# A change to a kernel

A Trainium2 kernel in raw Bass. Each change is traced through the code before it is run; then its result is given, and at the end why.

## The inputs

From the reference program:

~~~python
D_MODEL = 1024
BATCH = 1
SEQ = 256
DEPTH = 2
RET_WIDTH = D_MODEL // 2
RET_HEAD_DIM = 64
RET_HEADS = RET_WIDTH // RET_HEAD_DIM
DIFF_WIDTH = D_MODEL - RET_WIDTH
DIFF_HEAD_DIM = 64
DIFF_V_DIM = 2 * DIFF_HEAD_DIM
DIFF_HEADS = DIFF_WIDTH // DIFF_V_DIM
MIX_WIDTH = RET_WIDTH + DIFF_WIDTH
D_IN_PROJ = 4 * RET_WIDTH + 3 * DIFF_WIDTH
D_FF = -(-8 * D_MODEL // (3 * 256)) * 256
CHUNK = 128
Q_BLOCK = 128
EPS = 1e-6
MIX_WIDTH_2 = D_MODEL
GROUP_WIDTH = MIX_WIDTH_2 // 4
MIX_HEAD_DIM = 64
MIX_HEADS = MIX_WIDTH_2 // MIX_HEAD_DIM
SC_WIDTH = GROUP_WIDTH
SC_KERNEL = 3
MLA_HEADS = 4
MLA_NOPE = 64
MLA_ROPE = 32
MLA_V = GROUP_WIDTH // MLA_HEADS
MLA_Q_RANK = 256
MLA_KV_RANK = 128
ROPE_THETA = 10000.0
CF_WIDTH = GROUP_WIDTH
CF_KERNEL = 31
SWA_Q_HEADS = 4
SWA_KV_HEADS = 2
SWA_HEAD_DIM = GROUP_WIDTH // SWA_Q_HEADS
WINDOW = 128
PEER_HEADS = 8
PEER_NKEYS = 128
PEER_EXPERTS = PEER_NKEYS * PEER_NKEYS
PEER_QDIM = 256
PEER_HALF = PEER_QDIM // 2
PEER_TOPK = 16
def setup_inputs(seed=0):
    out = dict(first_inputs(seed))
    for name, value in second_inputs(seed + 1).items():
        if name != "x":
            out[name + "_2"] = value
    return out
def setup_inputs(seed=0):
    import zlib
    import numpy as np
    out = dict(_drawn_inputs(seed))
    spreads = {}
    factors = {'ret_norm_g': 3.207,
     'dq_norm_g': 3.043,
     'dk_norm_g': 2.896,
     'diff_norm_g': 2.78,
     'mla_q_norm_2': 8.0,
     'mla_kv_norm_2': 7.001,
     'cf_dw_b_2': 4.803,
     'cf_ln_g_2': 7.205,
     'cf_ln_b_2': 6.94,
     'swa_sinks_2': 8.0,
     'mix_norm_g_2': 4.957}
    for name, (base, spread) in spreads.items():
        noise = np.random.default_rng([zlib.crc32(name.encode()), seed]).standard_normal(out[name].shape)
        drawn = base * np.exp(spread * noise) if base else spread * noise
        out[name] = __import__('jax').numpy.asarray(drawn.astype(out[name].dtype))
    for name, factor in factors.items():
        out[name] = (out[name] * factor).astype(out[name].dtype)
    return out
~~~

## The kernel

This version passes the check below. Parts that the changes do not touch are left out, as marked.

~~~python
from contextlib import ExitStack
import numpy as np
import concourse.bass as bass
from concourse import mybir
F32 = mybir.dt.float32
F32R = mybir.dt.float32r
BF16 = mybir.dt.bfloat16
U32 = mybir.dt.uint32
I32 = mybir.dt.int32
ALU = mybir.AluOpType
ACT = mybir.ActivationFunctionType
AX_X = mybir.AxisListType.X
P = 128
DEPTH = 2
SEQ = 256
D = 1024
TT = SEQ // P
DT = D // P
CH = 1024
D_FF = 2816
FF_BLOCKS = D_FF // P
# ... lines 22 to 25 left out
REPLACED = -3.0e38
PI = 3.14159250
RH = 8
DH = 4
AH = 4
QK = 96
# ... lines 32 to 37 left out
N1_MIX = 8 + 5 * 4
N1 = N1_MIX + 8 + 3 * FF_BLOCKS
N2_MIX = 13 + 4 + 1
N2 = N2_MIX + 8 + 16
RAW1, PAIR1 = 3, 6
RAW2, PAIR2 = 4, 4
DVE_LOW = range(8, 22)
SC, MLA, CF, SW = range(4)
EARLY = 3
AHEAD = 2
ROT = 4
# ... lines 49 to 56 left out
BATCH_ROWS = [range(n, n + BATCH) for n in range(0, ROWS - SINGLES, BATCH)] + [range(n, n + 1) for n in range(ROWS - SINGLES, ROWS)]
# ... lines 58 to 71 left out
def spans(fields):
    out, at = {}, 0
    for k, n in fields.items():
        out[k] = (at, at + n)
        at += n
# ... lines 77 to 101 stand in the diff
def plan2():
    p = [(f"xT{i}", "dve", 0) for i in range(4)]
# ... lines 104 to 121 left out
def two_blocks_kernel(nc, x_in, pos_in, stream, col1, row1, col2, row2, small2, sub2, inv_in, table, out):
# ... lines 123 to 126 left out
    with ExitStack() as ctx:
        def sb(name, shape, dt=F32):
            return ctx.enter_context(nc.sbuf_tensor(name, shape, dt))
        def sem(name):
            return ctx.enter_context(nc.semaphore(name))
# ... lines 132 to 134 left out
        ident = sb("ident", [P, P])
        iota_k = sb("iota_k", [P, NK])
        rel = sb("rel", [P, 3 * P])
        after = sb("after", [P, 3 * P])
        before = sb("before", [P, 3 * P])
# ... lines 140 to 151 left out
        eps1 = sb("eps1", [P, 1])
# ... lines 153 to 161 left out
        with ExitStack() as until_rows:
            def split_sb(name, shape):
                return until_rows.enter_context(nc.sbuf_tensor(name, shape, F32R))
            w_split = split_sb("w_split", [P, 2 * RING, CH])
            hT_hi = split_sb("hT_hi", [P, DT, SEQ])
# ... lines 167 to 173 left out
        used = [0]
        def carve(*shape):
            n = int(np.prod(shape))
            a = arena[:, used[0]:used[0] + n]
            used[0] += n
            assert used[0] <= ARENA, used[0]
            if len(shape) == 1:
                return a
            names = "abcd"[:len(shape)]
            return a.rearrange(f"p ({' '.join(names)}) -> p {' '.join(names)}", **dict(zip(names[1:], shape[1:])))
        used[0] = ARENA - 2 * 512
        hid = carve(2, SEQ)
        gated_hid = carve(2, SEQ)
# ... lines 187 to 212 stand in the diff
        negmax = st1[:, 104:120].rearrange("p (k m) -> p k m", m=2)
        sums = st1[:, 120:136].rearrange("p (k m) -> p k m", m=2)
        rsum = st1[:, 136:152].rearrange("p (k m) -> p k m", m=2)
        rowmax = st1[:, 152:168].rearrange("p (k m) -> p k m", m=2)
        dece = st1[:, 168:184]
# ... lines 218 to 224 stand in the diff
        mix2 = carve(TT, D)
        hpre = mix2
# ... lines 227 to 246 left out
        used[0] = HALF
# ... lines 248 to 258 left out
        used[0] = queries_from
        arena_rows = [carve(PAIR_ROW) for _ in range(4)]
        pqT = carve(2, 2, SEQ)
        used[0] = routing_from
# ... lines 263 to 285 left out
        slots = arena_rows + [spare_row, norm_row] + [late_rows[k] for k in (2, 3, 1, 4)] + [late_rows[k] for k in (0, 5, 6, 7)] + [sub_row]
# ... lines 287 to 314 left out
        ps = ctx.enter_context(nc.psum_tensor("ps", [P, 8, 512], F32))
        FF_BANK = 6
        acc = [ps[:, i, :] for i in range(4)]
# ... lines 318 to 330 left out
        w_ready = [sem(f"w_ready{i}") for i in range(max(RAW1, RAW2))]
        first = sem("layer_first")
# ... lines 333 to 338 left out
        w_used = sem("w_used")
        xhi_ready = sem("xhi_ready")
# ... lines 341 to 361 stand in the diff
        negmax_ready = sem("negmax_ready")
        exp_ready = sem("exp_ready")
# ... lines 364 to 381 left out
        diag_ready = sem("diag_ready")
        row_used = sem("row_used")
# ... lines 384 to 397 stand in the diff
            return bank(banks, name)
        def after_emptied(eng, banks, name):
            who, n = banks.nth[name]
            eng.wait_ge(emptied[who], n)
        class Steps:
            def __init__(self, eng, s):
                self.eng, self.s, self.n = eng, s, 0
            def __call__(self, ins):
                ins.then_inc(self.s, 1)
                self.n += 1
            def settle(self):
                self.eng.wait_ge(self.s, self.n)
# ... lines 410 to 422 left out
        def _(sp):
            def load(c, slot):
                sp.dma_start(raw[:, slot, :], stream[c]).then_inc(w_ready[slot], 16)
# ... lines 426 to 493 left out
        def _(pe):
# ... lines 495 to 503 left out
                def take(self):
                    self.made(self.c)
                    slot = pair_of(self.c, self.slots, self.narrow)
                    self.c += 1
                    return w_hi[slot], w_lo[slot]
                def mm(self, o, lhsT, rhs, start, stop, signal=None):
                    ins = nc.tensor.matmul(o, lhsT, rhs, start=start, stop=stop)
                    if signal is not None:
                        ins.then_inc(signal, 1)
                    elif self.owed:
                        ins.then_inc(w_used, self.owed)
                        self.owed = 0
                    return ins
                def mm3(self, o, a, b, start, stop, signal=None):
                    self.mm(o, a[0], b[0], start, False)
                    self.mm(o, a[0], b[1], False, False)
                    return self.mm(o, a[1], b[0], False, stop, signal)
            def part(pair, *at):
                return tuple(x[at] for x in pair)
# ... lines 523 to 549 left out
            def token_group(w, outs, signal):
                for c in range(DT // 2):
                    ww = [x.rearrange("p (d c) -> p d c", d=2) for x in w.take()]
                    w.rows(2 * c)
                    for t in range(TT):
                        for k in range(2):
                            d = 2 * c + k
                            end = d == DT - 1
                            w.mm3(outs[t], part(hT, ALL, d, slice(t * P, (t + 1) * P)), part(ww, ALL, k), d == 0, end,
                                  signal if end else None)
                    w.owed += 1
            def hidden_blocks(w, n, ups, unroll, at_bank):
# ... lines 562 to 577 left out
                def way_out(at, i, parity, u, owed, start, stop):
                    ww = chunk(at, i)
                    pe.wait_ge(hidw_ready, i * unroll + (u + 1))
                    w.owed += owed
                    for t in range(TT):
                        for c in range(2):
                            end = t == TT - 1 and c == 1
                            w.mm3(acc[2 * t + c], (hidw_hi[:, parity, t * P:(t + 1) * P], hidw_lo[:, parity, t * P:(t + 1) * P]),
                                  part(ww, ALL, slice(c * 512, (c + 1) * 512)), start, stop,
                                  out_full if stop and c == 1 else w_used if end else None)
# ... lines 588 to 601 left out
                w.c += n * per
            def block1():
# ... lines 604 to 615 stand in the diff
                    for s in range(TT):
                        w.mm(b[:, s * SEQ:(s + 1) * SEQ], rqkT[r, 4 + h // 2, s * P:(s + 1) * P],
                             rqkT[r, h // 2, :], True, True, bank_full if s else None)
                def ret_out(h):
                    after_emptied(pe, B, f"S{h}")
                    for t in range(TT):
                        for s in range(TT):
                            end = h == RH - 1 and t == TT - 1 and s == TT - 1
# ... lines 624 to 627 left out
                after_emptied(pe, B, "rv1")
                for h in range(RH):
# ... lines 630 to 673 stand in the diff
                B = banks2
                w = Stream(PAIR2, N2_NARROW, lambda c: low_part_made(pe, c))
# ... lines 676 to 685 left out
                ww = [x[:, 0:DT * 32].rearrange("p (d c) -> p d c", d=DT) for x in w.take()]
                for d in range(DT):
                    end = d == DT - 1
# ... lines 689 to 698 left out
                ins.then_inc(bank_full, 1)
# ... lines 700 to 857 left out
        def _(pool):
# ... lines 859 to 890 left out
            def low_part(c, at, raws, pairs, narrow):
                pool.wait_ge(hi_ready, c + 1)
                if at >= pairs:
                    pool.wait_ge(w_used, c - at + used_before(at, pairs, narrow))
# ... lines 895 to 897 left out
            def split_layer(n, raws, pairs, pause, between):
# ... lines 899 to 906 left out
                    between()
# ... lines 908 to 932 stand in the diff
                def turned(x, n):
                    return x.unsqueeze(2).broadcast_to([P, TT, n, 16])
# ... lines 935 to 956 left out
            def fetch_rows():
                for c in range(2 * HEADS_FIRST - 2):
                    query_low_part(c // 2, c % 2)
                for n in range(ROWS):
# ... lines 961 to 972 left out
                    if n == FREE_SLOTS:
                        pool.wait_ge(w_used, N2_NARROW - 2)
                    if n == ALL_SLOTS_FROM:
                        pool.wait_ge(w_used, N2)
# ... lines 977 to 979 left out
                    pool.indirect_dma_start(
                        out=slots[slot_of[n]], out_offset=None, in_=table,
# ... lines 982 to 988 stand in the diff
                enter_layer(pool, "pool", l + (1 + DEPTH))
# ... lines 990 to 997 left out
        def _(act):
            A = nc.scalar.activation
            def root(n, std, ms, scale, eps):
                if n is not None:
                    act.wait_ge(ms_ready, n)
                A(std, ms, ACT.Sqrt, bias=eps[:, 0:1], scale=scale).then_inc(std_ready, 1)
            class Split:
                def __init__(self, raws, pairs, head, narrow):
                    self.raws, self.pairs, self.head, self.narrow, self.c = raws, pairs, head, narrow, 0
                def one(self, c, i=0, step=0):
                    slot = c % self.raws
                    act.wait_ge(w_ready[slot], i * (16 * step // self.raws) + 16 * (c // self.raws + 1))
                    if c >= self.pairs:
                        act.wait_ge(w_used, i * step + used_before(c, self.pairs, self.narrow))
                    A(w_hi[pair_of(c, self.pairs, self.narrow)], raw[:, slot, :], ACT.Copy).then_inc(hi_ready, 1)
                def upto(self, n):
                    n = min(n + AHEAD, self.head)
                    for c in range(self.c, n):
                        self.one(c)
                    self.c = max(self.c, n)
            def filled(B, w, name):
                w.upto(B.chunks[name])
                return take_bank(act, B, name)
            def empty_transposed(B, w, name, scale):
                for i in range(4):
                    b = filled(B, w, f"{name}{i}")
                    if scale is None:
                        ins = A(hT_hi[:, 2 * i:2 * i + 2, :], b.rearrange("p (k t) -> p k t", k=2), ACT.Copy)
                    else:
                        for k in range(2):
# ... lines 1028 to 1033 stand in the diff
            def hidden(w, base, n, ups, unroll, func, at_bank):
                per = ups + 1
                def one(i, u, free, ahead):
# ... lines 1037 to 1041 left out
                    A(hid[:, u % 2, :], ps[:, at_bank + u % 2, 0:SEQ], func).then_inc(hid_ready, 1)
# ... lines 1043 to 1050 left out
            def block1():
# ... lines 1052 to 1055 left out
                w.upto(0)
                act.wait_ge(par_ready, 32)
                empty_transposed(B, w, "xT", col1_sb[:, 0:DT])
# ... lines 1059 to 1080 stand in the diff
                    for m in range(2):
# ... lines 1082 to 1104 stand in the diff
                hidden(w, base, FF_BLOCKS, 2, 2, ACT.Silu, FF_BANK)
            def block2():
# ... lines 1107 to 1113 left out
                for t in range(TT):
                    b = filled(B, w, f"m{t}")
                    for k, (a, z) in enumerate(((0, 256), (256, 384))):
                        A(sq2[:, t * 512 + a:t * 512 + z], b[:, a:z], ACT.Square, scale=(z - a) ** -0.5,
                          accum_out=ss_m[:, 2 * t + k:2 * t + k + 1]).then_inc(act_step, 1)
                    A(mtok[:, t, :], b, ACT.Copy).then_inc(emptied["act"], 1)
# ... lines 1120 to 1122 left out
                A(krf, b[0:32, 0:SEQ], ACT.Copy).then_inc(emptied["act"], 1)
# ... lines 1124 to 1130 left out
                ins.then_inc(emptied["act"], 1)
# ... lines 1132 to 1135 left out
                def exps(k):
                    act.wait_ge(negmax_ready, k + 1)
                    for t in range(TT):
                        n = (t + 1) * P
                        ins = A(prob2[:, k % 4, t, 0:n], prob2[:, k % 4, t, 0:n], ACT.Exp, bias=negmax2[:, k, t:t + 1],
                                accum_out=sums2[:, k, t:t + 1])
                    if k < AH:
                        ins = A(esink[:, k, :], negmax2[:, k, :], ACT.Exp, bias=sinks[:, k:k + 1])
                    ins.then_inc(exp_ready, 1)
# ... lines 1145 to 1165 left out
                def mix_high(name, g):
                    b = take_bank(act, B, name)
                    for k in range(2):
                        f = 2 * g + k
                        ins = A(hT_hi[:, f, :], b[:, k * SEQ:(k + 1) * SEQ], ACT.Copy, scale=col("mix_g")[:, f:f + 1])
                    ins.then_inc(xhi_ready, 1)
# ... lines 1172 to 1248 left out
        def _(dve):
# ... lines 1250 to 1289 left out
                step.settle()
                dve.sem_inc(angles_ready, 1)
# ... lines 1292 to 1299 stand in the diff
                        if scale is None:
                            f = slice(2 * i, 2 * i + 2)
# ... lines 1302 to 1309 left out
                        ins.then_inc(emptied["dve"], 1)
            def gated(i, unroll, u, base, ups, value, gate, free):
                s = u % 2
                dve.wait_ge(hid_ready, i * unroll + (u + 1))
                if free:
                    first = isinstance(i, int) and i == 0 and u < 2
                    dve.wait_ge(w_used, base + u - 1 if first else i * (unroll * (ups + 1)) + (base + (ups + 1) * (u - 1) + ups))
# ... lines 1317 to 1326 left out
            def over(x, n):
                return x.unsqueeze(2).broadcast_to([P, x.shape[1], n])
            def under(x, g):
                return x.unsqueeze(1).broadcast_to([P, g, x.shape[1]])
            def grouped(x, g):
                return x.rearrange("p (g c) -> p g c", g=g)
            def slice_of(t):
                return slice(P - t * P, P - t * P + SEQ)
            def norm_x(step, n):
# ... lines 1336 to 1341 left out
                for t in range(TT):
                    V.tensor_scalar(xn[:, t, :], x_res[:, t, :], rstd_x[:, t:t + 1], None,
                                    ALU.mult).then_inc(rows_ready, 1)
            def block1(l):
                B = banks1
                step = Steps(dve, dve_step)
                empty_transposed = Transposed()
# ... lines 1349 to 1360 left out
                empty_transposed(B, "xT", col1_sb[:, 0:DT])
                dve.wait_ge(lame_ready, 1)
# ... lines 1363 to 1407 stand in the diff
                    if h >= 2:
# ... lines 1409 to 1413 left out
                    ins.then_inc(emptied["dve"], 1)
                    after_emptied(dve, B, f"sc{k}")
                    V.tensor_scalar(negmax[:, k, :], rowmax[:, k, :], -1.0, None, ALU.mult).then_inc(negmax_ready, 1)
                def difference(h):
                    dve.wait_ge(exp_ready, 2 * h + 2)
                    one, two = 2 * h, 2 * h + 1
                    step(V.reciprocal(rsum[:, one:two + 1, :], sums[:, one:two + 1, :]))
# ... lines 1421 to 1459 stand in the diff
                        x = x_res[:, t, c * 512:(c + 1) * 512]
                        step(V.tensor_tensor(x, x, acc[2 * t + c], ALU.add))
# ... lines 1462 to 1471 left out
                for t in range(TT):
                    dve.wait_ge(out_full, LAST_SUMS - TT + t + 1)
# ... lines 1474 to 1477 left out
            def layer_norm(step, n, full, dst, g, b, stats, mean_var, std, rstd, signal):
                half = lambda c: slice(c * 512, (c + 1) * 512)
                for count, banks in full:
                    dve.wait_ge(out_full, count)
# ... lines 1482 to 1827 left out
def _feature_chunk(w, c):
    return w[:, c:c + P].reshape(DT, P, P).transpose(1, 0, 2).reshape(P, CH)
def _token_chunks(w, c):
    x = w[:, c:c + 512].reshape(DT // 2, 2, P, 512).transpose(0, 2, 1, 3)
    return [x[i].reshape(P, CH) for i in range(DT // 2)]
def _woven(ups, downs):
    out = list(ups[0])
    for j in range(len(downs)):
        if j + 1 < len(ups):
            out += ups[j + 1]
# ... lines 1838 to 1848 stand in the diff
def _stream2(w_in, w_out, w_q):
    at = dict(scb=0, scc=256, sch=512, cq=768, cfa=1184, cfg=1440, swq=1696, swk=1952, swv=2080)
    q = w_in[:, at["swq"]:at["swk"]].reshape(D, AH, 64)[:, [0, 2, 1, 3]].reshape(D, 256)
# ... lines 1852 to 1859 left out
    halves = [_token_chunks(w_out, c) for c in (0, 512)]
# ... lines 1861 to 1907 left out
~~~

## The check

Each version is built for the chip and then run in the instruction-level simulator with its race detector on. The run must end, and the outputs must be finite and agree with the reference within bounds. A version can fail by a data race, a semaphore race, a deadlock, NaN or inf, wrong values, a read of memory that it has not written, or a refusal by the build. The simulator fills memory that was never written with NaN and refuses most reads of bytes that still belong to an earlier tile. The race detector takes semaphore waits and drains, with what follows from them, as order. Queue order serves between TensorE's matmuls and transposes, except in the row-tile case below; on another engine it does not order a compute instruction's write after an earlier compute instruction's read, whatever the distance. It also counts as data races, when nothing orders them, two engines on one PSUM bank and 32-partition quadrant, reads included; two matmuls from different row tiles of one tiling mode into one bank and quadrant; and two Pool instructions in which different Q7 cores both read or both write the same 16 partitions, the cores being counted from each operand's start partition. A wait on an engine's compute instruction covers its earlier compute instructions. Most reads of SBUF or PSUM bytes last written under another tensor's name are refused, padding included.

## Change 1, to the kernel above

~~~diff
--- before.py
+++ after.py
@@ -77,25 +77,33 @@
     return out, at
 class Banks:
     def __init__(self, plan):
-        self.plan = [(name, who) for name, who, _ in plan]
-        self.index = {name: i for i, (name, _, _) in enumerate(plan)}
-        self.nth = {}
-        self.chunks = {}
-        count, chunks = {}, 0
-        for name, who, n in plan:
-            count[who] = count.get(who, 0) + 1
+        self.index, self.slot, self.held, self.nth, self.chunks = {}, {}, {}, {}, {}
+        count, chunks, latest = {}, 0, {}
+        for at, (name, who, n) in enumerate(plan):
             chunks += n
-            self.nth[name] = (who, count[who])
+            if name is None:
+                continue
+            if isinstance(who, str):
+                count[who] = count.get(who, 0) + 1
+                self.index[name] = len(self.index)
+                self.nth[name] = (who, count[who])
+            else:
+                self.nth[name] = who
+            self.slot[name] = at % ROT
+            self.held[name] = latest.get(at % ROT)
+            latest[at % ROT] = name
             self.chunks[name] = chunks
 def plan1():
     p = [(f"xT{i}", "dve", 0) for i in range(4)]
-    p += [(f"qk{i}", "act", 2) for i in range(4)]
-    p += [(f"{g}{t}", who, 4 * (t == 0)) for g, who in (("dq", "dve"), ("dk", "dve"), ("rv", "act"), ("dv", "act"),
-                                                        ("rg", "act")) for t in range(TT)]
+    p += [("qk0", "act", 8 + 2), ("qk1", "act", 2), ("qk2", "act", 2)]
+    p += [("dT0", "act", 0), ("dT1", "act", 0), ("qk3", "act", 2)]
+    p += [(f"sc{k}", "dve", 0) for k in range(4)]
+    p += [("rv0", "act", 4), ("rv1", "act", 0), ("dT2", "act", 0), ("dT3", "act", 0), ("rg0", "act", 4), ("rg1", "act", 0)]
+    p += [(f"sc{k}", "dve", 0) for k in range(4, 2 * DH)]
+    p += [("dv0", "act", 4), ("dv1", "act", 0)]
     p += [(f"S{h}", "dve", 0) for h in range(RH)]
-    p += [(f"dT{h}", "act", 0) for h in range(DH)]
-    p += [(f"sc{k}", "dve", 0) for k in range(2 * DH)]
-    p += [(f"aT{h}", "act", 0) for h in range(DH)]
+    p += [("aT0", "act", 0), ("aT1", "act", 0), ("do0", ("rows", 2 * TT), 0), ("do1", ("rows", 2 * TT), 0)]
+    p += [("aT2", "act", 0), ("aT3", "act", 0), (None, None, 0), (None, None, 0)]
     p += [(f"mT{i}", "dve", 0) for i in range(4)]
     p += [(f"fT{i}", "dve", 8 * (i == 0)) for i in range(4)]
     return Banks(p)
@@ -187,26 +195,27 @@
         used[0] = 0
         xn = carve(TT, D)
         rqkT = carve(8, SEQ)
-        ret = rqkT[:, 0:4, :].rearrange("p k t -> p (k t)").rearrange("p (t c) -> p t c", t=TT)
         rv = carve(TT, 512)
         rgate = carve(TT, 512)
         dqk = carve(TT, 2, 512)
         dv = carve(TT, 512)
-        decay_flat = carve(RH * 3 * P)
-        decay = decay_flat.rearrange("p (h c) -> p h c", h=RH)
-        dqkT = decay_flat[:, 0:DH * 2 * SEQ].rearrange("p (h k t) -> p h k t", h=DH, k=2)
-        ret_sq = decay_flat[:, DH * 2 * SEQ:DH * 2 * SEQ + TT * 512].rearrange("p (t c) -> p t c", t=TT)
+        decay = carve(RH, 3 * P)
         scm = carve(2, TT, SEQ)
-        attnT = scm
+        ret_sq = scm.rearrange("p k s t -> p (k s t)").rearrange("p (t c) -> p t c", t=TT)
+        falling = scm.rearrange("p k s t -> p (k s t)").rearrange("p (h c) -> p h c", h=RH)
         prob = carve(4, 2, SEQ)
-        sq = prob[:, 0:2].rearrange("p k m c -> p k (m c)")
-        attn = carve(4, SEQ)
+        sq = prob.rearrange("p k m c -> p k (m c)")
+        attn_first = carve(4, SEQ)
+        attn_last = dqk[:, 0].rearrange("p k c -> p (k c)").rearrange("p (n c) -> p n c", n=4)
         mix = xn
-        st1 = carve(456)
+        def attn(h, t):
+            return (attn_first if h < 2 else attn_last)[:, TT * (h % 2) + t, :]
+        st1 = carve(464)
         ss_x, std_x, rstd_x = st1[:, 0:2], st1[:, 2:4], st1[:, 4:6]
         ss_r, std_r, rstd_r = (st1[:, 256 + 16 * k:272 + 16 * k].rearrange("p (t g) -> p t g", t=TT) for k in range(3))
         ss_d, std_d, rstd_d = (st1[:, 304 + 8 * k:312 + 8 * k].rearrange("p (t g) -> p t g", t=TT) for k in range(3))
         gd = st1[:, 328:456]
+        ndec = st1[:, 456:464]
         ss_g = st1[:, 8:40].rearrange("p (t b g) -> p t b g", t=TT, b=2)
         std_g = st1[:, 40:72].rearrange("p (t b g) -> p t b g", t=TT, b=2)
         rstd_g = st1[:, 72:104].rearrange("p (t b g) -> p t b g", t=TT, b=2)
@@ -218,7 +227,9 @@
         lam_s, lam_e, lam = st1[:, 184:186], st1[:, 186:188], st1[:, 188:189]
         lam_d = st1[:, 189:190]
         gq = st1[:, 192:256]
-        used1, used[0] = used[0], 0
+        dqkT = carve(DH, 2, SEQ)
+        attnT = carve(2, TT, SEQ)
+        used[0] = 0
         HALF = 9500
         st2 = carve(328)
         routing_from = used[0]
@@ -341,21 +352,22 @@
         gate_step = sem("gate_step")
         bank_full = sem("bank_full")
         emptied = dict(act=sem("act_emptied"), dve=sem("dve_emptied"))
+        dqk_full = sem("dqk_full")
+        rgate_ready = sem("rgate_ready")
+        squared = sem("squared")
         dve_step = sem("dve_step")
         act_step = sem("act_step")
         ms_ready = sem("ms_ready")
         std_ready = sem("std_ready")
         rows_ready = sem("rows_ready")
+        emptied["rows"] = rows_ready
         dec_ready = sem("dec_ready")
         dist_ready = sem("dist_ready")
         decay_ready = sem("decay_ready")
         lam_ready = sem("lam_ready")
         lame_ready = sem("lame_ready")
         out_full = sem("out_full")
-        ret_copied = sem("ret_copied")
         pool_step = sem("pool_step")
-        retsq_ready = sem("retsq_ready")
-        rstd_ready = sem("rstd_ready")
         mixnorm_ready = sem("mixnorm_ready")
         retmix_ready = sem("retmix_ready")
         dqk_ready = sem("dqk_ready")
@@ -384,14 +396,12 @@
         tile_ready = sem("tile_ready")
         last = sem("layer_last")
         banks1, banks2 = plan1(), plan2()
-        assert [4 + banks1.index[f"fT{i}"] % ROT for i in range(2)] == [FF_BANK, FF_BANK + 1]
+        assert [4 + banks1.slot[f"fT{i}"] for i in range(2)] == [FF_BANK, FF_BANK + 1]
         def bank(banks, name):
-            return ps[:, 4 + banks.index[name] % ROT, :]
+            return ps[:, 4 + banks.slot[name], :]
         def open_bank(pe, banks, name):
-            i = banks.index[name]
-            if i >= ROT:
-                who, n = banks.nth[banks.plan[i - ROT][0]]
-                pe.wait_ge(emptied[who], n)
+            if banks.held[name] is not None:
+                after_emptied(pe, banks, banks.held[name])
             return bank(banks, name)
         def take_bank(eng, banks, name):
             eng.wait_ge(bank_full, banks.index[name] + 1)
@@ -604,12 +614,44 @@
                 B = banks1
                 w = Stream(PAIR1, N1, lambda c: pe.wait_ge(lo_ready, c + 1))
                 transpose_rows(w, B, "xT", xn, 0)
-                for i in range(4):
+                for k in range(2):
+                    token_group(w, [acc[2 * k + t] for t in range(TT)], dqk_full)
+                def features(i):
                     b = open_bank(pe, B, f"qk{i}")
                     for k in range(2):
                         feature_block(w, b[:, k * SEQ:(k + 1) * SEQ], bank_full if k else None)
-                for g in ("dq", "dk", "rv", "dv", "rg"):
+                def tokens(g):
                     token_group(w, [open_bank(pe, B, f"{g}{t}") for t in range(TT)], bank_full)
+                def turned(h):
+                    b = open_bank(pe, B, f"dT{h}")
+                    for k in range(2):
+                        for t in range(TT):
+                            ins = nc.tensor.transpose(b[:, k * SEQ + t * P:k * SEQ + (t + 1) * P],
+                                                      dqk[:, t, k, h * P:(h + 1) * P], ident[:])
+                    ins.then_inc(bank_full, 1)
+                def diff_scores(k):
+                    h, m = k // 2, k % 2
+                    b = open_bank(pe, B, f"sc{k}")
+                    after_emptied(pe, B, f"dT{h}")
+                    r = slice(64 * m, 64 * m + 64)
+                    for t in range(TT):
+                        w.mm(b[:, t * SEQ:(t + 1) * SEQ], dqkT[r, h, 0, t * P:(t + 1) * P], dqkT[r, h, 1, :],
+                             True, True, bank_full if t else None)
+                for i in range(3):
+                    features(i)
+                pe.wait_ge(dqk_ready, 1)
+                for h in range(2):
+                    turned(h)
+                features(3)
+                for k in range(4):
+                    diff_scores(k)
+                tokens("rv")
+                for h in range(2, DH):
+                    turned(h)
+                tokens("rg")
+                for k in range(4, 2 * DH):
+                    diff_scores(k)
+                tokens("dv")
                 def ret_scores(h):
                     b = open_bank(pe, B, f"S{h}")
                     r = slice(64 * (h % 2), 64 * (h % 2) + 64)
@@ -630,44 +672,62 @@
                     if h + 1 < RH:
                         ret_scores(h + 1)
                     ret_out(h)
-                pe.wait_ge(dqk_ready, 1)
-                for h in range(DH):
-                    b = open_bank(pe, B, f"dT{h}")
-                    for k in range(2):
-                        for t in range(TT):
-                            ins = nc.tensor.transpose(b[:, k * SEQ + t * P:k * SEQ + (t + 1) * P],
-                                                      dqk[:, t, k, h * P:(h + 1) * P], ident[:])
-                    ins.then_inc(bank_full, 1)
-                for k in range(2 * DH):
-                    h, m = k // 2, k % 2
-                    b = open_bank(pe, B, f"sc{k}")
-                    after_emptied(pe, B, f"dT{h}")
-                    r = slice(64 * m, 64 * m + 64)
-                    for t in range(TT):
-                        w.mm(b[:, t * SEQ:(t + 1) * SEQ], dqkT[r, h, 0, t * P:(t + 1) * P], dqkT[r, h, 1, :],
-                             True, True, bank_full if t else None)
-                def diff_out(h):
-                    after_emptied(pe, B, f"aT{h}")
-                    for t in range(TT):
-                        for s in range(TT):
-                            end = h == DH - 1 and t == TT - 1 and s == TT - 1
-                            w.mm(acc[2 + t][:, h * P:(h + 1) * P], attnT[:, h % 2, s, t * P:(t + 1) * P],
-                                 dv[:, s, h * P:(h + 1) * P], s == 0, s == TT - 1, out_full if end else None)
-                for h in range(DH):
+                def attn_turned(h):
                     b = open_bank(pe, B, f"aT{h}")
                     pe.wait_ge(attn_ready, TT * (h + 1))
                     for s in range(TT):
                         for t in range(TT):
                             ins = nc.tensor.transpose(b[:, s * SEQ + t * P:s * SEQ + (t + 1) * P],
-                                                      attn[:, (TT * h + t) % 4, s * P:(s + 1) * P], ident[:])
+                                                      attn(h, t)[:, s * P:(s + 1) * P], ident[:])
                     ins.then_inc(bank_full, 1)
-                    if h >= 1:
-                        diff_out(h - 1)
-                diff_out(DH - 1)
-                pe.wait_ge(retmix_ready, TT)
-                transpose_rows(w, B, "mT", mix, TT)
+                def diff_out(h):
+                    after_emptied(pe, B, f"aT{h}")
+                    for t in range(TT):
+                        for s in range(TT):
+                            end = h == DH - 1 and t == TT - 1 and s == TT - 1
+                            w.mm(sums[t][:, h * P:(h + 1) * P], attnT[:, h % 2, s, t * P:(t + 1) * P],
+                                 dv[:, s, h * P:(h + 1) * P], s == 0, s == TT - 1, out_full if end else None)
+                attn_turned(0)
+                attn_turned(1)
+                after_emptied(pe, B, "dv1")
+                sums = [open_bank(pe, B, f"do{t}") for t in range(TT)]
+                for h in range(DH):
+                    diff_out(h)
+                    if h + 2 < DH:
+                        attn_turned(h + 2)
+                def mix_turned(half, ready, n):
+                    at = (2 * half, 2 * half + 1)
+                    bs = [open_bank(pe, B, f"mT{i}") for i in at]
+                    for t in range(TT):
+                        pe.wait_ge(ready, n + t + 1)
+                        for i, b in zip(at, bs):
+                            for k in range(2):
+                                f = 2 * i + k
+                                ins = nc.tensor.transpose(b[:, k * SEQ + t * P:k * SEQ + (t + 1) * P],
+                                                          mix[:, t, f * P:(f + 1) * P], ident[:])
+                            if t == TT - 1:
+                                ins.then_inc(bank_full, 1)
+                            elif w.owed:
+                                ins.then_inc(w_used, w.owed)
+                                w.owed = 0
+                def way_out(c, g):
+                    ww = [x.rearrange("p (d c) -> p d c", d=2) for x in w.take()]
+                    after_emptied(pe, B, f"mT{g}")
+                    for t in range(TT):
+                        for k in range(2):
+                            first_part, last_part = g == 0 and k == 0, g == DT // 2 - 1 and k == 1
+                            w.mm3(acc[2 * t + c], part(hT, ALL, 2 * g + k, slice(t * P, (t + 1) * P)), part(ww, ALL, k),
+                                  first_part, last_part, out_full if last_part else None)
+                    w.owed += 1
+                mix_turned(0, retmix_ready, 0)
+                way_out(0, 0)
+                way_out(0, 1)
+                way_out(1, 0)
+                mix_turned(1, rows_ready, TT)
+                way_out(1, 1)
                 for c in range(2):
-                    token_group(w, [acc[2 * t + c] for t in range(TT)], out_full)
+                    for g in (2, 3):
+                        way_out(c, g)
                 transpose_rows(w, B, "fT", xn, 2 * TT)
                 hidden_blocks(w, FF_BLOCKS, 2, 2, FF_BANK)
             def block2():
@@ -908,25 +968,14 @@
                 with pool.Fori(0, (n - head) // turn) as i:
                     for k in range(turn):
                         low_part(i * turn + (head + k), head + k, raws, pairs, n)
-            def retention_norm():
-                step = Steps(pool, pool_step)
+            def gains_of_gate():
                 T = pool.tensor_tensor
                 after_emptied(pool, banks1, "rg1")
                 pool.wait_ge(par_ready, 32)
                 g = row1_sb[:, slice(*r1["ret_g"])].unsqueeze(1).broadcast_to([P, RH, 64])
                 for t in range(TT):
                     x = rgate[:, t, :].rearrange("p (h c) -> p h c", h=RH)
-                    step(T(x, x, g, ALU.mult))
-                pool.wait_ge(ret_copied, TT)
-                for t in range(TT):
-                    T(ret_sq[:, t, :], ret[:, t, :], ret[:, t, :], ALU.mult).then_inc(retsq_ready, 1)
-                pool.wait_ge(rstd_ready, 1)
-                for t in range(TT):
-                    x = ret[:, t, :].rearrange("p (h c) -> p h c", h=RH)
-                    step(T(x, x, rstd_r[:, t, :].unsqueeze(2).broadcast_to([P, RH, 64]), ALU.mult))
-                step.settle()
-                for t in range(TT):
-                    T(mix[:, t, 0:512], ret[:, t, :], rgate[:, t, :], ALU.mult).then_inc(retmix_ready, 1)
+                    T(x, x, g, ALU.mult).then_inc(rgate_ready, 1)
             def rotate():
                 T = pool.tensor_tensor
                 step = Steps(pool, pool_step)
@@ -982,7 +1031,7 @@
                         in_offset=bass.IndirectOffsetOnAxis(ap=picked[:, u, at:at + 1], axis=0)).then_inc(row_landed[slot_of[n]], 16)
             with pool.Fori(0, DEPTH) as l:
                 enter_layer(pool, "pool", l + 1)
-                split_layer(N1, RAW1, PAIR1, N1_MIX + AHEAD, retention_norm)
+                split_layer(N1, RAW1, PAIR1, N1_MIX + 1, gains_of_gate)
                 leave_layer(pool, "pool", lo_ready, N1)
             second_constants()
             with pool.Fori(0, DEPTH) as l:
@@ -1028,6 +1077,10 @@
                             f = 2 * i + k
                             ins = A(hT_hi[:, f, :], b[:, k * SEQ:(k + 1) * SEQ], ACT.Copy, scale=scale[:, f:f + 1])
                     ins.then_inc(xhi_ready, 1)
+            def mix_high(B, w, half):
+                for i in (2 * half, 2 * half + 1):
+                    b = filled(B, w, f"mT{i}")
+                    A(hT_hi[:, 2 * i:2 * i + 2, :], b.rearrange("p (k t) -> p k t", k=2), ACT.Copy).then_inc(xhi_ready, 1)
             def empty(B, w, name, dst, n=512, func=ACT.Copy, scale=1.0):
                 b = filled(B, w, name)
                 A(dst, b[:, 0:n], func, scale=scale).then_inc(emptied["act"], 1)
@@ -1059,22 +1112,30 @@
                 A(dece, row1_sb[:, slice(*r1["dec"])], ACT.Exp).then_inc(dec_ready, 1)
                 act.wait_ge(lam_ready, 1)
                 A(lam_e, lam_s, ACT.Exp).then_inc(lame_ready, 1)
-                for i in range(4):
+                act.wait_ge(dec_ready, 1)
+                A(ndec, dece[:, 0:RH], ACT.Copy, scale=-1.0).then_inc(dec_ready, 1)
+                act.wait_ge(dec_ready, 2)
+                def group_squares(k):
+                    act.wait_ge(dqk_full, TT * (k + 1))
+                    for t in range(TT):
+                        A(sq[:, TT * k + t, :], acc[2 * k + t], ACT.Square).then_inc(squared, 1)
+                for h in range(RH):
+                    if h % 2 == 0:
+                        w.upto(1 + h // 2)
+                    A(decay[:, h, 0:P], rel[:, 0:P], ACT.Exp, scale=dece[:, RH + h:RH + h + 1])
+                    A(decay[:, h, 2 * P:], rel[:, 2 * P:], ACT.Exp, scale=ndec[:, h:h + 1])
+                w.upto(5)
+                group_squares(0)
+                act.wait_ge(dist_ready, 1)
+                A(decay[:, :, P:2 * P], decay[:, :, P:2 * P], ACT.Exp).then_inc(decay_ready, 1)
+                w.upto(8)
+                group_squares(1)
+                w.upto(10)
+                root(2, std_g, ss_g, 1.0 / 64, eps1)
+                def features(i):
                     empty(B, w, f"qk{i}", rqkT[:, 2 * i:2 * i + 2, :].rearrange("p k t -> p (k t)"),
                           scale=1.0 if i < 2 else 64 ** -0.5)
-                act.wait_ge(dist_ready, 1)
-                A(decay, decay, ACT.Exp, scale=-1.0).then_inc(decay_ready, 1)
-                for t in range(TT):
-                    empty(B, w, f"rv{t}", rv[:, t, :])
-                root(2, std_g, ss_g, 1.0 / 64, eps1)
-                for t in range(TT):
-                    empty(B, w, f"dv{t}", dv[:, t, :])
-                for t in range(TT):
-                    empty(B, w, f"rg{t}", rgate[:, t, :], func=ACT.Silu)
-                act.wait_ge(out_full, 1)
-                for t in range(TT):
-                    nc.scalar.copy(ret[:, t, :], acc[t]).then_inc(ret_copied, 1)
-                for h in range(DH):
+                def turned(h):
                     empty(B, w, f"dT{h}", dqkT[:, h].rearrange("p k t -> p (k t)"))
                 def exps(k):
                     act.wait_ge(negmax_ready, k + 1)
@@ -1082,23 +1143,47 @@
                         ins = A(prob[:, k % 4, m, :], prob[:, k % 4, m, :], ACT.Exp, bias=negmax[:, k, m:m + 1],
                                 accum_out=sums[:, k, m:m + 1])
                     ins.then_inc(exp_ready, 1)
+                def attn_turned(h):
+                    empty(B, w, f"aT{h}", attnT[:, h % 2].rearrange("p s t -> p (s t)"))
+                for i in range(3):
+                    features(i)
+                turned(0)
+                turned(1)
+                features(3)
                 for k in range(4):
                     exps(k)
-                for h in range(DH):
-                    empty(B, w, f"aT{h}", attnT[:, h % 2].rearrange("p s t -> p (s t)"))
-                    if h < 2:
-                        exps(4 + 2 * h)
-                        exps(5 + 2 * h)
+                    w.upto(17 + k // 2)
+                for t in range(TT):
+                    empty(B, w, f"rv{t}", rv[:, t, :])
+                turned(2)
+                turned(3)
+                for t in range(TT):
+                    empty(B, w, f"rg{t}", rgate[:, t, :], func=ACT.Silu)
+                for k in range(4, 2 * DH):
+                    exps(k)
+                    w.upto(24 + (k - 4) // 2)
+                for t in range(TT):
+                    empty(B, w, f"dv{t}", dv[:, t, :])
+                w.upto(N1_MIX + 4)
+                act.wait_ge(out_full, 1)
+                for t in range(TT):
+                    A(ret_sq[:, t, :], acc[t], ACT.Square).then_inc(squared, 1)
+                attn_turned(0)
+                attn_turned(1)
                 root(3, std_r, ss_r, 1.0 / 64, eps1)
+                attn_turned(2)
+                attn_turned(3)
+                mix_high(B, w, 0)
                 act.wait_ge(out_full, 2)
                 for t in range(TT):
                     for h in range(DH):
                         c = slice(h * P, (h + 1) * P)
-                        ins = A(sq[:, t, c], acc[2 + t][:, c], ACT.Square, accum_out=ss_d[:, t, h:h + 1])
+                        ins = A(sq[:, t, c], bank(B, f"do{t}")[:, c], ACT.Square, accum_out=ss_d[:, t, h:h + 1])
                 ins.then_inc(act_step, 1)
                 act.wait_ge(act_step, 1)
                 A(std_d, ss_d, ACT.Sqrt, bias=eps1[:, 0:1], scale=1.0 / 128).then_inc(std_ready, 1)
-                empty_transposed(B, w, "mT", None)
+                w.upto(N1_MIX + 5)
+                mix_high(B, w, 1)
                 w.upto(B.chunks["fT0"])
                 root(4, std_x, ss_x, 1.0 / D, eps1)
                 empty_transposed(B, w, "fT", col1_sb[:, DT:2 * DT])
@@ -1292,8 +1377,8 @@
             class Transposed:
                 def __init__(self):
                     self.n = 0
-                def __call__(self, B, name, scale):
-                    for i in range(4):
+                def __call__(self, B, name, scale, some=range(4)):
+                    for i in some:
                         self.n += 1
                         dve.wait_ge(xhi_ready, self.n)
                         b = bank(B, f"{name}{i}")
@@ -1363,45 +1448,32 @@
                 step(V.tensor_tensor(lam_d, lam_e[:, 0:1], lam_e[:, 1:2], ALU.subtract))
                 step.settle()
                 step(V.tensor_tensor(lam, lam_d, par("lam_init"), ALU.add))
-                dve.wait_ge(dec_ready, 1)
-                for h in range(RH):
-                    step(V.tensor_scalar(decay[:, h], after[:], dece[:, h:h + 1], None, ALU.mult))
-                step.settle()
-                for h in range(RH):
-                    step(V.scalar_tensor_tensor(out=decay[:, h], in0=before[:], scalar=dece[:, RH + h:RH + h + 1],
-                                                in1=decay[:, h], op0=ALU.mult, op1=ALU.add))
+                dve.wait_ge(dec_ready, 2)
+                whole = [P, RH, P]
+                middle = rel[:, P:2 * P].unsqueeze(1).broadcast_to(whole)
+                step(V.tensor_tensor(falling, middle, ndec.unsqueeze(2).broadcast_to(whole), ALU.mult))
+                step(V.tensor_tensor(decay[:, :, P:2 * P], middle, dece[:, RH:2 * RH].unsqueeze(2).broadcast_to(whole), ALU.mult))
+                step.settle()
+                step(V.tensor_tensor(decay[:, :, P:2 * P], decay[:, :, P:2 * P], falling, ALU.min))
                 step.settle()
                 dve.sem_inc(dist_ready, 1)
-                for k, g in enumerate(("dq", "dk")):
-                    for t in range(TT):
-                        b = take_bank(dve, B, f"{g}{t}")
-                        V.tensor_copy(dqk[:, t, k, :], b).then_inc(emptied["dve"], 1)
-                    for t in range(TT):
-                        after_emptied(dve, B, f"{g}{t}")
-                        step(V.tensor_tensor(sq[:, t, :], dqk[:, t, k, :], dqk[:, t, k, :], ALU.mult))
-                    step.settle()
-                    for t in range(TT):
-                        step(V.tensor_reduce(ss_g[:, t, k, :], grouped(sq[:, t, :], 8), AX_X, ALU.add))
+                for k in range(2):
+                    for t in range(TT):
+                        dve.wait_ge(squared, TT * k + t + 1)
+                        step(V.tensor_reduce(ss_g[:, t, k, :], grouped(sq[:, TT * k + t, :], 8), AX_X, ALU.add))
                 root_of(step, 2)
                 step(V.reciprocal(rstd_g, std_g))
                 step.settle()
                 for k in range(2):
                     for t in range(TT):
-                        x = grouped(dqk[:, t, k, :], 8)
-                        step(V.tensor_tensor(x, x, over(rstd_g[:, t, k, :], 64), ALU.mult))
+                        step(V.tensor_tensor(grouped(dqk[:, t, k, :], 8), grouped(acc[2 * k + t], 8),
+                                             over(rstd_g[:, t, k, :], 64), ALU.mult))
                 step.settle()
                 for k in range(2):
                     for t in range(TT):
                         x = grouped(dqk[:, t, k, :], 8)
                         ins = V.tensor_tensor(x, x, under(gq if k == 0 else par("dk_g"), 8), ALU.mult)
                 ins.then_inc(dqk_ready, 1)
-                dve.wait_ge(decay_ready, 1)
-                for h in range(RH):
-                    b = take_bank(dve, B, f"S{h}")
-                    for s in range(TT):
-                        ins = V.tensor_tensor(scm[:, h % 2, s, :], b[:, s * SEQ:(s + 1) * SEQ], decay[:, h, slice_of(s)],
-                                              ALU.mult)
-                    ins.then_inc(emptied["dve"], 1)
                 def biased(k):
                     h = k // 2
                     b = take_bank(dve, B, f"sc{k}")
@@ -1421,39 +1493,52 @@
                     step.settle()
                     step(V.tensor_scalar(rsum[:, two, :], rsum[:, two, :], lam, None, ALU.mult))
                     step.settle()
-                    if h >= 2:
-                        dve.wait_ge(bank_full, B.index[f"aT{h - 2}"] + 1)
-                    slots = [(TT * h + t) % 4 for t in range(TT)]
-                    for t in range(TT):
-                        step(V.tensor_scalar(attn[:, slots[t], :], prob[:, two % 4, t, :], rsum[:, two, t:t + 1], None,
+                    for t in range(TT):
+                        step(V.tensor_scalar(attn(h, t), prob[:, two % 4, t, :], rsum[:, two, t:t + 1], None,
                                              ALU.mult))
                     step.settle()
                     for t in range(TT):
-                        V.scalar_tensor_tensor(out=attn[:, slots[t], :], in0=prob[:, one % 4, t, :],
-                                               scalar=rsum[:, one, t:t + 1], in1=attn[:, slots[t], :],
+                        V.scalar_tensor_tensor(out=attn(h, t), in0=prob[:, one % 4, t, :],
+                                               scalar=rsum[:, one, t:t + 1], in1=attn(h, t),
                                                op0=ALU.mult, op1=ALU.subtract).then_inc(attn_ready, 1)
-                for h in range(DH):
-                    biased(2 * h)
-                    biased(2 * h + 1)
-                    if h >= 1:
-                        difference(h - 1)
-                difference(DH - 1)
-                dve.wait_ge(retsq_ready, TT)
-                for t in range(TT):
+                for k in range(4):
+                    biased(k)
+                difference(0)
+                difference(1)
+                for k in range(4, 2 * DH):
+                    biased(k)
+                difference(2)
+                difference(3)
+                dve.wait_ge(decay_ready, 1)
+                for h in range(RH):
+                    b = take_bank(dve, B, f"S{h}")
+                    for s in range(TT):
+                        ins = V.tensor_tensor(scm[:, h % 2, s, :], b[:, s * SEQ:(s + 1) * SEQ], decay[:, h, slice_of(s)],
+                                              ALU.mult)
+                    ins.then_inc(emptied["dve"], 1)
+                for t in range(TT):
+                    dve.wait_ge(squared, 2 * TT + t + 1)
                     step(V.tensor_reduce(ss_r[:, t, :], grouped(ret_sq[:, t, :], RH), AX_X, ALU.add))
                 root_of(step, 3)
-                V.reciprocal(rstd_r, std_r).then_inc(rstd_ready, 1)
-                dve.wait_ge(out_full, 2)
+                step(V.reciprocal(rstd_r, std_r))
+                step.settle()
+                for t in range(TT):
+                    step(V.tensor_tensor(grouped(mix[:, t, 0:512], RH), grouped(acc[t], RH), over(rstd_r[:, t, :], 64), ALU.mult))
+                step.settle()
+                dve.wait_ge(rgate_ready, TT)
+                for t in range(TT):
+                    V.tensor_tensor(mix[:, t, 0:512], mix[:, t, 0:512], rgate[:, t, :], ALU.mult).then_inc(retmix_ready, 1)
+                empty_transposed(B, "mT", None, (0, 1))
                 at = [(t, h, slice(h * P, (h + 1) * P)) for t in range(TT) for h in range(DH)]
                 dve.wait_ge(std_ready, 4)
                 step(V.reciprocal(rstd_d, std_d))
                 step.settle()
                 for t, h, c in at:
-                    ins = V.scalar_tensor_tensor(out=mix[:, t, 512 + h * P:512 + (h + 1) * P], in0=acc[2 + t][:, c],
+                    ins = V.scalar_tensor_tensor(out=mix[:, t, 512 + h * P:512 + (h + 1) * P], in0=bank(B, f"do{t}")[:, c],
                                                  scalar=rstd_d[:, t, h:h + 1], in1=gd, op0=ALU.mult, op1=ALU.mult)
                     if h == DH - 1:
                         ins.then_inc(rows_ready, 1)
-                empty_transposed(B, "mT", None)
+                empty_transposed(B, "mT", None, (2, 3))
                 for c in range(2):
                     dve.wait_ge(out_full, 2 + TT * (c + 1))
                     for t in range(TT):
@@ -1838,11 +1923,12 @@
         out.append(downs[j])
     return out
 def _stream1(w_in, w_out, w_gate, w_up, w_down):
-    out = [_feature_chunk(w_in, c) for c in range(0, 1024, P)]
-    for c in (2048, 2560, 1024, 3072, 1536):
+    out = _token_chunks(w_in, 2048) + _token_chunks(w_in, 2560)
+    out += [_feature_chunk(w_in, c) for c in range(0, 1024, P)]
+    for c in (1024, 1536, 3072):
         out += _token_chunks(w_in, c)
-    for c in (0, 512):
-        out += _token_chunks(w_out, c)
+    halves = [_token_chunks(w_out, c) for c in (0, 512)]
+    out += [halves[c][g] for gs in ((0, 1), (2, 3)) for c in range(2) for g in gs]
     out += _woven([[_feature_chunk(w_gate, f), _feature_chunk(w_up, f)] for f in range(0, D_FF, P)],
                   [w_down[f:f + P] for f in range(0, D_FF, P)])
     return out
~~~

### Trace

1. Inventory, in diff order.
- `Banks`/`plan1`: slot from list position mod 4; index skips the "do" entries, which are tied to `rows_ready` 4; placeholders add a gap.
- Arena: `dqkT`, `attnT` get own space; `ret_sq`, `falling` alias `scm`; `sq` covers all of `prob`; heads 2 and 3 of `attn` alias `dqk[:, 0]`; `ndec` at st1 456:464.
- Semaphores: `dqk_full`, `rgate_ready`, `squared` added, three removed.
- PE: dq/dk go to `acc[0..3]`; differential scores precede retention; mix transposed in halves; `way_out` interleaved.
- Pool: only gate gains, pause at N1_MIX+1.
- Act: decay tails, squares, new order. DVE: middle decay, norms, new order. Host: stream order.

2. Slots. Positions: xT 0-3, qk0-2 4-6, dT0 7 (slot 3), dT1 8 (0), qk3 9 (1), sc0-3 10-13, rv 14-15, dT2-3 16-17, rg 18-19, sc4-7 20-23, dv 24-25, S0-7 26-33, aT0-1 34-35, do0-1 36-37 (slots 0,1), aT2-3 38-39 (slots 2,3), gap, mT 42-45, fT 46-49. fT0 and fT1 have slots 2 and 3, hence banks 6 and 7; the assert holds.

3. Does `bank_full` follow the index? PE emits xT, qk0-2, dT0-1, qk3, sc0-3, rv, dT2-3, rg, sc4-7, dv, S0-7, aT0-3, mT0-3, fT. "do" emits none and has no index. Same order, so `index + 1` is right.

4. Emptied counts. Act: qk0-2 1-3, dT0-1 4-5, qk3 6, rv 7-8, dT2-3 9-10, rg 11-12, dv 13-14, aT 15-18; its code runs in that order. DVE: xT 1-4, sc0-3 5-8, sc4-7 9-12, S 13-20, mT 21-24; biased, S loop, halves match. `rows_ready`: norm_x 1-2, differential mix 3-4. mT2 holds do0 and waits 4, after both DVE reads; Act's reads precede through `std_ready` 4.

5. `acc` reuse. dq/dk fill banks 0-3; Act squares after `dqk_full` 2 and 4; DVE reads after `std_ready` 2, so after all four squares. PE waits `dqk_ready` 1 before any later `acc` write. `ret_out` writes banks 0, 1; `way_out(0,0)` rewrites bank 0 after `retmix_ready` 2, which follows the DVE reads. Two readers never meet on a bank. Each DVE instruction there has one PSUM input.

6. `out_full`: ret 1, diff 2, then c=0 gives 3,4 and c=1 gives 5,6. DVE waits 4 and 6. Matches.

7. Streams. Chunks: dq 0-3, dk 4-7, qk 8-15, rv(1024) 16-19, rg(1536) 20-23, dv(3072) 24-27. Out: (0,0)(0,1)(1,0)(1,1)(0,2)(0,3)(1,2)(1,3), exactly the PE order, with `mix_turned(1)` between the third and fourth. Plan sums 10,12,14,16,20,24,28,36 agree.

8. Can the pair ring deadlock, PAIR1=6? Act `upto(5)` makes chunks to 6, needing about one used chunk; PE has lo of 0 and 1. `upto(8)` makes 9, needing 4 used; the increment rides on chunk 4's first matmul, whose high part exists. At qk3 chunk 17 needs 12, reported by chunk 12. At rg0 chunk 25 needs 20: transposes carry no `w_used`, but rg's first matmul does, and chunk 20 was made at rv. At dv0 chunk 29 needs 24, reported by sc4's unsignalled matmul, done before `exps(4)`. `upto(32)` makes 33, needing 28, reported by S0's first matmul. `upto(33)` makes 34, needing 29, reported by `way_out(0,1)`. Pool's pause after 29 lows needs high 28, made at dv0, and rg1 emptied, earlier. No cycle.

9. Cross-engine cycle at the mix? DVE makes `retmix_ready` from `squared` 5,6, `std_ready` 3 and `rgate_ready` 2; none needs differential output. Act empties aT2/3, takes mT0/1, then waits `out_full` 2, which PE gave before `mix_turned(0)`. DVE then empties mT0/1 and waits `std_ready` 4. It progresses.

10. `prob`/`sq`. Group squares fill four slots; DVE reduces, `root_of` waits a later DVE event and Act's answer, then `biased` overwrites. Same-queue write after read: biased(4) rewrites prob[0], read by difference(0); `step.settle()` inside difference(1) covers it. biased(6) rewrites prob[2], read by difference(1)'s last instruction; `after_emptied(dve, B, f"sc{k}")` in biased(4) and (5) covers it. The final squares into prob[0:2] follow `out_full` 2, thus every difference.

11. Does `attn_last` clobber `dqk` under PE? difference(2) follows sc4 full, issued by PE after `turned(3)`; a wait on it covers the transposes. DVE's own read of `dqk` is covered by biased waits. attn_first holds 2*TT=4 rows, so removing the old aT wait is harmless.

12. `scm`. `falling` is 8*128=1024, the full size; settled before S0. DVE writes scm[h%2] after S{h} is full, which follows `ret_out(h-2)`. Act writes `ret_sq` after `out_full` 1. `attnT[0]` is rewritten after aT2, behind `diff_out(0)`; aT3 behind `diff_out(1)`.

13. Decay values. `slice_of` makes column minus P minus partition the query-key distance, so the first third is negative and the last positive, if `rel` is that distance. Then exp(rel*dece[8+h]) and exp(-rel*dece[h]) are right, and in the middle the min of -d*rel and d'*rel picks the nonpositive branch. `ndec` is ordered by `dec_ready` 2 for both readers. Act writes outer thirds, DVE the middle; `dist_ready` and `decay_ready` order the rest. The fill of `rel` and Act's order behind it are left out; Act is already past `lam_ready` and the xT banks.

14. hT halves: `mix_high(0)` writes features 0-3 after PE finished dv; `mix_high(1)` writes 4-7 while PE reads 0-3. `xhi_ready` 5-6 and 7-8 match `self.n`. PE waits mT{g} emptied before each `way_out`. `w.owed` is cleared at t=0.

15. Row tiles: sc and S matmuls of 64 rows enter a bank only after its previous holder is emptied, so no two tiles meet.

16. Space: block 1 totals 19920 words against 16840; ARENA is left out, so the assert cannot be formed. hid/gated_hid at the tail may overlap attnT, but Act writes hid after hidden matmuls that follow `diff_out`. Users of `used1` or `banks.plan`, and the layer reset, are unseen; the new semaphores sit between `layer_first` and `layer_last` as the others do.

17. Weighing: no printed line yields a fault. The riskiest access is biased(6) over prob[2], closed by the `after_emptied` waits in biased(4) and (5). Residual risk lies in `rel` and arena size. The forecast is a pass.

Verdict before the run: it passes the check (chance of passing: 80 in 100).

### Result

The version passed the check. It also gave the right result on a Trainium2 chip.

## Why change 1 passed

A near version was refused by the build:

~~~text
AssertionError: tensor_tensor: in0 and in1 cannot both be in PSUM; an instruction reads at most one non-scalar input from PSUM (copy one to SBUF first)
  line 1987, in kernel: two_blocks_kernel(nc, *args, out)
  line 1322, in two_blocks_kernel: @block.vector
  line 1907, in _: n_steps = layer(l)
  line 1453, in block1: step(V.tensor_tensor(sq[:, t, :], acc[2 * k + t], acc[2 * k + t], ALU.mult))
~~~

From that version to this one:

~~~diff
--- before.py
+++ after.py
@@ -205,5 +205,5 @@
         falling = scm.rearrange("p k s t -> p (k s t)").rearrange("p (h c) -> p h c", h=RH)
         prob = carve(4, 2, SEQ)
-        sq = prob[:, 0:2].rearrange("p k m c -> p k (m c)")
+        sq = prob.rearrange("p k m c -> p k (m c)")
         attn_first = carve(4, SEQ)
         attn_last = dqk[:, 0].rearrange("p k c -> p (k c)").rearrange("p (n c) -> p n c", n=4)
@@ -355,4 +355,5 @@
         dqk_full = sem("dqk_full")
         rgate_ready = sem("rgate_ready")
+        squared = sem("squared")
         dve_step = sem("dve_step")
         act_step = sem("act_step")
@@ -1115,4 +1116,8 @@
                 A(ndec, dece[:, 0:RH], ACT.Copy, scale=-1.0).then_inc(dec_ready, 1)
                 act.wait_ge(dec_ready, 2)
+                def group_squares(k):
+                    act.wait_ge(dqk_full, TT * (k + 1))
+                    for t in range(TT):
+                        A(sq[:, TT * k + t, :], acc[2 * k + t], ACT.Square).then_inc(squared, 1)
                 for h in range(RH):
                     if h % 2 == 0:
@@ -1120,7 +1125,10 @@
                     A(decay[:, h, 0:P], rel[:, 0:P], ACT.Exp, scale=dece[:, RH + h:RH + h + 1])
                     A(decay[:, h, 2 * P:], rel[:, 2 * P:], ACT.Exp, scale=ndec[:, h:h + 1])
-                w.upto(6)
+                w.upto(5)
+                group_squares(0)
                 act.wait_ge(dist_ready, 1)
                 A(decay[:, :, P:2 * P], decay[:, :, P:2 * P], ACT.Exp).then_inc(decay_ready, 1)
+                w.upto(8)
+                group_squares(1)
                 w.upto(10)
                 root(2, std_g, ss_g, 1.0 / 64, eps1)
@@ -1158,4 +1166,7 @@
                     empty(B, w, f"dv{t}", dv[:, t, :])
                 w.upto(N1_MIX + 4)
+                act.wait_ge(out_full, 1)
+                for t in range(TT):
+                    A(ret_sq[:, t, :], acc[t], ACT.Square).then_inc(squared, 1)
                 attn_turned(0)
                 attn_turned(1)
@@ -1448,11 +1459,7 @@
                 dve.sem_inc(dist_ready, 1)
                 for k in range(2):
-                    dve.wait_ge(dqk_full, TT * (k + 1))
-                    step.settle()
-                    for t in range(TT):
-                        step(V.tensor_tensor(sq[:, t, :], acc[2 * k + t], acc[2 * k + t], ALU.mult))
-                    step.settle()
-                    for t in range(TT):
-                        step(V.tensor_reduce(ss_g[:, t, k, :], grouped(sq[:, t, :], 8), AX_X, ALU.add))
+                    for t in range(TT):
+                        dve.wait_ge(squared, TT * k + t + 1)
+                        step(V.tensor_reduce(ss_g[:, t, k, :], grouped(sq[:, TT * k + t, :], 8), AX_X, ALU.add))
                 root_of(step, 2)
                 step(V.reciprocal(rstd_g, std_g))
@@ -1510,9 +1517,6 @@
                                               ALU.mult)
                     ins.then_inc(emptied["dve"], 1)
-                dve.wait_ge(out_full, 1)
-                for t in range(TT):
-                    step(V.tensor_tensor(ret_sq[:, t, :], acc[t], acc[t], ALU.mult))
-                step.settle()
-                for t in range(TT):
+                for t in range(TT):
+                    dve.wait_ge(squared, 2 * TT + t + 1)
                     step(V.tensor_reduce(ss_r[:, t, :], grouped(ret_sq[:, t, :], RH), AX_X, ALU.add))
                 root_of(step, 3)
~~~

The rule, stated by the message and the PSUM skill page, is that a VectorE instruction takes at most one tensor input from PSUM. On trn2 a second one is read as zeros without an error. The change leaves the dq/dk products and the retention sums in `acc` and normalises them there, so the squares are the place most easily broken.

The near version squared on DVE with `V.tensor_tensor(sq[:, t, :], acc[2 * k + t], acc[2 * k + t], ALU.mult)`, and the assertion names that line. Its twin, `V.tensor_tensor(ret_sq[:, t, :], acc[t], acc[t], ALU.mult)`, breaks the same rule, though the message stops at the first.

Here Act squares with the one-input `A(sq[:, TT * k + t, :], acc[2 * k + t], ACT.Square)` and likewise into `ret_sq`. DVE reduces from SBUF behind `dve.wait_ge(squared, ...)`, at 1 to 4 and then 5 and 6. Its later multiplies pair one `acc` operand with an SBUF scale. They follow `std_ready` 2 or 3, which Act signals after the squares, so the two engines do not read one bank together. Widening `sq` to all of `prob` gives four separate 512-word rows, so the second pair of squares does not overwrite the first before its reduction.

The trace in hindsight. The forecast was right. Step 5 decided it: "Each DVE instruction there has one PSUM input" is the rule that the near version broke, and the same step orders the Act squares before the DVE reads. Step 10 adds the four rows of `sq`. The slots, the chunk sums and the 19920 and 16840 words recount correctly. Step 8 leaned on the left-out `used_before`, step 13 on the left-out fill of `rel`, and step 16 on the unprinted `ARENA`. The result settles that the arena fits, that the decay values agree with the reference and that the chunk order does not deadlock.

To carry over. When a change makes VectorE read matmul results straight from PSUM instead of an SBUF copy, count the PSUM tensor inputs of every such instruction, a square written as x times x included. If the square moves to ScalarE, check that a wait keeps the two engines' reads of that bank apart.
